# A change to a kernel

A Trainium2 kernel in raw Bass. Each change is traced through the code before it is run; then its result is given, and at the end why.

## The inputs

From the reference program:

~~~python
D_MODEL = 1024
BATCH = 1
SEQ = 256
DEPTH = 1
CHUNK = 64
HEAD_DIM = 64
N_RWKV_HEADS = 8
N_FOX_HEADS = 8
D_RWKV = N_RWKV_HEADS * HEAD_DIM
D_FOX = N_FOX_HEADS * HEAD_DIM
D_MIX = D_RWKV + D_FOX
DECAY_LORA = 64
AAA_LORA = 64
GATE_LORA = 128
R_OFF = 0
K_OFF = D_RWKV
V_OFF = 2 * D_RWKV
WD_OFF = 3 * D_RWKV
AD_OFF = WD_OFF + DECAY_LORA
GD_OFF = AD_OFF + AAA_LORA
RWKV_COLS = GD_OFF + GATE_LORA
FOX_COLS = 4 * D_FOX + N_FOX_HEADS
D_IN = RWKV_COLS + FOX_COLS
Q_BLOCK = 128
N_EXPERTS = 32
TOP_K = 4
D_EXPERT = D_MODEL
SWIGLU_ALPHA = 1.702
SWIGLU_LIMIT = 7.0
EXPERT_BLOCK = 256
NORM_EPS = 1e-6
GN_EPS = 64e-5
N_MOD = 6
kernel_name = 'hybrid_rwkv7_fox_moe_adaln_block'
_drawn_inputs = setup_inputs
def setup_inputs(seed: int = 0):
    key = jax.random.key(seed)
    ks = jax.random.split(key, 32)
    f32 = jnp.float32
    L = DEPTH
    nrm = lambda k, shape, s: jax.random.normal(k, shape, f32) * s
    gain = lambda k, shape: 1.0 + 0.05 * jax.random.normal(k, shape, f32)
    return {
        'x': nrm(ks[0], (BATCH, SEQ, D_MODEL), 1.0),
        'c': nrm(ks[1], (BATCH, D_MODEL), 1.0),
        'w_ada': nrm(ks[2], (L, D_MODEL, N_MOD * D_MODEL), D_MODEL ** -0.5),
        'b_ada': nrm(ks[3], (L, N_MOD * D_MODEL), 0.02),
        'norm1_g': gain(ks[4], (L, D_MODEL)),
        'w_in': nrm(ks[5], (L, D_MODEL, D_IN), D_MODEL ** -0.5),
        'mu_shift': jax.random.uniform(ks[6], (L, RWKV_COLS), f32),
        'w0': jax.random.uniform(ks[7], (L, D_RWKV), f32, -6.0, -1.0),
        'w2': nrm(ks[8], (L, DECAY_LORA, D_RWKV), 0.5 * DECAY_LORA ** -0.5),
        'a0': nrm(ks[9], (L, D_RWKV), 0.5),
        'a2': nrm(ks[10], (L, AAA_LORA, D_RWKV), AAA_LORA ** -0.5),
        'g2': nrm(ks[11], (L, GATE_LORA, D_RWKV), GATE_LORA ** -0.5),
        'k_k': 0.85 + nrm(ks[12], (L, D_RWKV), 0.05),
        'k_a': gain(ks[13], (L, D_RWKV)),
        'r_k': nrm(ks[14], (L, N_RWKV_HEADS, HEAD_DIM), 0.1),
        'gn_w': gain(ks[15], (L, D_RWKV)),
        'gn_b': nrm(ks[16], (L, D_RWKV), 0.02),
        'b_f': jax.random.uniform(ks[17], (L, N_FOX_HEADS), f32, 1.0, 5.0),
        'q_norm_g': gain(ks[18], (L, HEAD_DIM)),
        'k_norm_g': gain(ks[19], (L, HEAD_DIM)),
        'o_norm_g': gain(ks[20], (L, HEAD_DIM)),
        'w_out': nrm(ks[21], (L, D_MIX, D_MODEL), D_MIX ** -0.5),
        'norm2_g': gain(ks[22], (L, D_MODEL)),
        'w_router': nrm(ks[23], (L, D_MODEL, N_EXPERTS), D_MODEL ** -0.5),
        'b_router': nrm(ks[24], (L, N_EXPERTS), 0.01),
        'w_gate_up': nrm(ks[25], (L, N_EXPERTS, D_MODEL, 2 * D_EXPERT), D_MODEL ** -0.5),
        'b_gate_up': nrm(ks[26], (L, N_EXPERTS, 2 * D_EXPERT), 0.02),
        'w_down': nrm(ks[27], (L, N_EXPERTS, D_EXPERT, D_MODEL), D_EXPERT ** -0.5),
        'b_down': nrm(ks[28], (L, N_EXPERTS, D_MODEL), 0.02),
        'final_g': gain(ks[29], (D_MODEL,)),
    }
def setup_inputs(seed=0):
    import zlib
    import numpy as np
    out = dict(_drawn_inputs(seed))
    spreads = {}
    factors = {'gn_w': 2.972,
     'gn_b': 4.077,
     'q_norm_g': 4.365,
     'k_norm_g': 4.3,
     'b_router': 3.106,
     'b_gate_up': 6.822,
     'b_down': 8.0}
    for name, (base, spread) in spreads.items():
        noise = np.random.default_rng([zlib.crc32(name.encode()), seed]).standard_normal(out[name].shape)
        drawn = base * np.exp(spread * noise) if base else spread * noise
        out[name] = jnp.asarray(drawn.astype(out[name].dtype))
    for name, factor in factors.items():
        out[name] = (out[name] * factor).astype(out[name].dtype)
    return out
~~~

## The kernel

This version passes the check below. Parts that the changes do not touch are left out, as marked.

~~~python
import concourse.bass as bass
from concourse import mybir
from contextlib import ExitStack
F32 = mybir.dt.float32
F32R = mybir.dt.float32r
I32 = mybir.dt.int32
I8 = mybir.dt.int8
U32 = mybir.dt.uint32
ALU = mybir.AluOpType
ACT = mybir.ActivationFunctionType
AX = mybir.AxisListType
P = 128
D = 1024
KT = D // P
T = 256
TT = T // P
HD = 64
NH = 8
NF = NH * HD // P
NC = 512
# ... lines 21 to 23 left out
NE = 32
TOPK = 4
CT = 4
CAP = P // CT
NQ = D // CT
MAXB = T // CAP
KSTEPS = 5
NI = NE + T * TOPK // CAP
# ... lines 32 to 35 left out
NOUT = D // NC
# ... lines 37 to 40 left out
STEPS = 2 * (len(LEVELS) - 1)
SRING = 3
WO_BANK = (4, 7, 2, 3)
RING_ORDER = (1, 3, 4, 5, 2, 0)
ORDER = (12, 13, 14, 15, 4, 5, 6, 7, 0, 1, 2, 3, 8, 9, 10, 11, 16, 17, 18, 19, 20, 21, 22, 23, 28, 29, 30, 24, 25, 26, 27)
NORM_EPS = 1e-6
# ... lines 47 to 57 left out
def build(nc, x, c, w_ada, b_ada, norm1_g, w_in, mu_shift, w0, w2, a0, a2, g2, k_k, k_a, r_k, gn_w,
          gn_b, b_f, q_norm_g, k_norm_g, o_norm_g, w_out, norm2_g, w_router, b_router, w_gate_up,
          b_gate_up, w_down, b_down, final_g, out, dbg=None):
    ctx = ExitStack()
    with ctx:
        sems = {}
        def S(name):
            if name not in sems:
                sems[name] = ctx.enter_context(nc.semaphore(name))
            return sems[name]
# ... lines 68 to 81 left out
        ident = both("ident", [P, P])
        items = both("items", [1, NI + 3], I32)
        n_items = both("n_items", [1, 2], I32)
        last_item = both("last_item", [1, NE], I32)
        first_item = both("first_item", [1, NE + 1], I32)
        pos = both("pos", [P, TT, NE])
        gates = both("gates", [P, TT, NE])
        slots = both("slots", [P, CAP])
        base = both.at
# ... lines 91 to 93 left out
        aT = moe("aT", [P, 4, 2, CAP])
# ... lines 95 to 97 left out
        onehot = moe("onehot", [P, TT, CAP])
        gatehot = moe("gatehot", [P, TT, CT, CAP])
        scat = moe("scat", [P, T])
# ... lines 101 to 103 left out
        bias_i = moe("bias_i", [P, 4, 4])
        assert moe.at <= base + 25 * SLOT
        def at_slot(n, name, shape, dt=F32, off=0):
            return place(name, shape, dt, base + n * SLOT + off)[0]
# ... lines 108 to 165 left out
        ones = tail("ones", [P, P])
# ... lines 167 to 199 left out
        x1 = at_slot(4, "x1", [P, TT, D])
        gate1 = at_slot(6, "gate1", [P, D])
        shift2 = at_slot(7, "shift2", [P, D])
        scale2 = at_slot(8, "scale2", [P, D])
        n2g = at_slot(9, "n2g", [P, D])
        h2 = at_slot(10, "h2", [P, TT, D])
# ... lines 206 to 212 stand in the diff
        top8 = rt("top8", [P, TT, 8])
        idx8 = rt("idx8", [P, TT, 8], U32)
        idxf = rt("idxf", [P, TT, 8])
        texp = rt("texp", [P, TT, TOPK])
        tsum = rt("tsum", [P, TT])
        gk = rt("gk", [P, TT, TOPK, NE])
        sel = rt("sel", [P, TT, NE])
        cnt = rt("cnt", [P, NE])
        ge = rt("ge", [P, MAXB, NE])
# ... lines 222 to 235 stand in the diff
        x1q = at_slot(22, "x1q", [P, D])
        yo = at_slot(4, "yo", [P, TT, D])
        yq = at_slot(6, "yq", [P, D])
        ss3 = at_slot(7, "ss3", [P, 2])
        rs3 = at_slot(7, "rs3", [P, 2], off=64)
        mod_d = nc.dram_tensor("mod_rows", [4 * D], F32, kind="Internal").ap()
        x1_d = nc.dram_tensor("x1_rows", [T, D], F32, kind="Internal").ap()
        bank = [ctx.enter_context(nc.psum_tensor(f"bank{i}", [P, NC], F32)) for i in range(8)]
# ... lines 244 to 294 left out
        def _(sp):
            sp.dma_start(x_sb[:, :, :], x[0].rearrange("(t p) n -> p t n", p=P)).then_inc(S("x_in"), 16)
            for n, (kind, j) in enumerate(stream):
# ... lines 298 to 302 left out
                w = min(NC, src.shape[1] - j * NC)
                sp.dma_start(raw[:, slot_of(n), :, 0:w], wview(src)[:, :, j * NC:j * NC + w])\
# ... lines 305 to 307 left out
            for cc in range(EC):
                sp.wait_ge(*ring_free[RING_ORDER[cc // 2]])
                if cc < KT:
                    load_gu(sp, 0, cc, 0)
                else:
                    load_dn(sp, 0, cc - KT)
            free = {17: (S("wo_mm"), 4), 6: (S("h2_ready"), TT), 8: (S("h2_ready"), TT), 14: (S("bias_T"), 1),
                    12: (S("router_mm"), 1), 4: (S("x1_out"), 16), 0: (S("init_mm"), 1), 2: (S("moe_free"), 1)}
            for u, n in enumerate(ODD):
                sp.wait_ge(*free[n])
                load_gu(sp, 1, u, 1)
            sp.wait_ge(S("items_ready"), 5)
            with sp.Fori(0, NE // 2 - 1) as q:
                for p in range(2):
                    e = 2 * q + 1 + p
                    before = sp.value_load(last_item[0:1, bass.ds(e - 1, 1)], min_val=0, max_val=NI)
# ... lines 324 to 339 left out
            sp.dma_start(gate2, mod_d[3 * D:4 * D].partition_broadcast(P)).then_inc(S("end_in"), 16)
# ... lines 341 to 345 left out
        def _(pool):
            made = [0]
            def step(ins):
                made[0] += 1
                ins.then_inc(S("pool_step"), 1)
                pool.wait_ge(S("pool_step"), made[0])
            g = nc.gpsimd
            def keep(t, pattern, base_, mult, op=ALU.is_ge, fill=0.0):
                step(g.affine_select(out=t, in_=t, compare_op=op, fill=fill, base=base_,
                                     pattern=pattern, channel_multiplier=mult))
# ... lines 356 to 358 left out
            g.memset(ones[:, :], 1.0).then_inc(S("consts"), 1)
# ... lines 360 to 367 left out
            for half in range(2):
                rows = slice(half * HD, half * HD + HD)
# ... lines 370 to 373 left out
            g.tensor_tensor(center[:, :], center[:, :], ident[:, :], ALU.add).then_inc(S("consts"), 1)
            step(g.memset(lev[:, :, :], 0))
            step(g.memset(levT[:, :, :], 0))
            for n, m in enumerate(LEVELS):
                nb = P // (2 * m)
                for t, half, lo_, hi_ in ((lev, 0, m, 2 * m - 1), (levT, 1, 0, m - 1)):
                    v = t[:, n, :].rearrange("p (b w) -> p b w", w=2 * m)[:, :, half * m:half * m + m]
                    step(g.memset(v, 1))
                    keep(v, [[-2 * m, nb], [0, m]], -lo_, 1)
                    keep(v, [[2 * m, nb], [0, m]], hi_, -1)
            for half in range(2):
# ... lines 385 to 391 stand in the diff
                g.tensor_copy(t[:, :, :], identd[:, :].unsqueeze(1).to_broadcast([P, NU, BLK])).then_inc(S("T_ident"), 1)
            pool.wait_ge(S("y_mm"), 3)
            pool.wait_ge(S("mod_out"), 16)
            pool.dma_start(x1[:, :, :], x[0].rearrange("(t p) n -> p t n", p=P)).then_inc(S("late_in"), 16)
            for n, t in enumerate((gate1, shift2, scale2)):
                pool.dma_start(t[:, :], mod_d[n * D:(n + 1) * D].partition_broadcast(P))\
# ... lines 398 to 404 stand in the diff
            step(g.memset(stri[:, :], 1.0))
# ... lines 406 to 412 stand in the diff
            pool.wait_ge(S("x1_out"), 16)
            def weigh(i):
                e_i = pool.value_load(items[0:1, bass.ds(i + 1, 1)], min_val=0, max_val=NE - 1)
                pool.wait_ge(S("onehot_ready"), i + 1)
                if not isinstance(i, int):
                    pool.wait_ge(S("st_mm"), i)
                for t in range(TT):
                    ins = g.tensor_tensor(gatehot[:, t, :, :], onehot[:, t, :].unsqueeze(1).to_broadcast([P, CT, CAP]),
                                          gates[:, t, bass.ds(e_i, 1)].unsqueeze(2).to_broadcast([P, CT, CAP]),
                                          ALU.mult)
                ins.then_inc(S("gatehot_ready"), 1)
            pool.wait_ge(S("items_ready"), 5)
            n_it = pool.value_load(n_items[0:1, 0:1], min_val=0, max_val=NI - NE) + NE
            pool.wait_ge(S("moe_free"), 1)
# ... lines 427 to 430 left out
        def _(act_e):
# ... lines 432 to 454 left out
            for t in range(TT):
                a.activation(xsq[:, t, :], x_sb[:, t, :], ACT.Square, accum_out=ss[:, t:t + 1])\
                 .then_inc(S("ss_ready"), 1)
            act_e.wait_ge(S("ms_ready"), 1)
            a.activation(rs[:, :], ss[:, :], ACT.Sqrt).then_inc(S("rms_ready"), 1)
# ... lines 460 to 462 left out
            a.activation(first4[:, :], bank[4][:, :], ACT.Copy).then_inc(S("quarters_ready"), 1)
# ... lines 464 to 491 left out
            def root(t, cols, k):
                act_e.wait_ge(S("hms"), k)
                a.activation(t[:, 0:cols], t[:, 0:cols], ACT.Sqrt).then_inc(S("hrms"), 1)
# ... lines 495 to 523 left out
            def take_tm(n):
# ... lines 525 to 527 left out
                a.activation(dst, bank[b][:, :], ACT.Copy).then_inc(S("tm_ev"), 1)
# ... lines 529 to 537 left out
            for cc in range(TT):
                act_e.wait_ge(S("mv_mm"), cc + 1)
                a.activation(MV[:, cc, :], bank[2 + cc][:, :], ACT.Copy).then_inc(S("mv_ev"), 1)
            take_tile(23)
            root(qkinv, 2 * T, 2)
            def take_x(s):
# ... lines 544 to 546 left out
                rows = slice(0, P) if s < STEPS - 2 else slice(HD, P)
                a.activation(XT_[rows, s % 2, :], bank[4][rows, :], ACT.Copy).then_inc(S("x_ev"), 1)
# ... lines 549 to 560 left out
            def soften(h):
                act_e.wait_ge(S("smax"), h + 1)
                for t in range(TT):
                    cols = slice(0, P) if t == 0 else slice(P, 3 * P)
# ... lines 565 to 567 left out
            def take_prT(h):
# ... lines 569 to 571 left out
                a.activation(prT[:, h % 2, :], bank[5][:, 0:3 * P], ACT.Copy).then_inc(S("prT_ready"), 1)
# ... lines 573 to 579 left out
            a.activation(last8[:, :], bank[3][:, :], ACT.Copy).then_inc(S("quarters_ready"), 1)
            take_prT(3)
            for n, (dst, b) in enumerate(((TMV[:, 0, :], 4), (TMV[:, 1, :], 6), (TA[:, :], 7))):
                act_e.wait_ge(S("tx_mm"), n + 1)
                a.activation(dst, bank[b][:, :], ACT.Copy).then_inc(S("tx_ev"), 1)
# ... lines 585 to 590 left out
            a.activation(mrows[:, :], bank[3][0:NROWS, :], ACT.Copy).then_inc(S("mrows_ready"), 1)
            act_e.wait_ge(S("mrows_ready"), 1)
            act_e.dma_start(mod_d.rearrange("(r n) -> r n", n=NC), mrows[:, :]).then_inc(S("mod_out"), 16)
# ... lines 594 to 597 left out
            for t in range(2):
                act_e.wait_ge(S("y_mm"), 2 + t)
                a.activation(yT[:, 2 * t:2 * t + 2, :], bank[(7, 4)[t]][:, :].rearrange("p (m t) -> p m t", m=2),
                             ACT.Copy).then_inc(S("yT_ready"), 1)
# ... lines 602 to 606 left out
            for m in range(NF):
                act_e.wait_ge(S("sums_mm"), 13)
                i = a.activation(yT[:, m, :], bank[(7, 4)[m // 2]][:, (m % 2) * T:(m % 2) * T + T], ACT.Copy,
# ... lines 610 to 612 left out
            for t in range(2):
                a.activation(osq[:, 2 * t:2 * t + 2, :], bank[2 + t][:, :].rearrange("p (m t) -> p m t", m=2),
                             ACT.Square).then_inc(S("osq"), 1)
# ... lines 616 to 636 stand in the diff
                    act_e.wait_ge(S("scattered"), i + 1)
                a.activation(evy[:, :], bank[1][:, 0:NQ], ACT.Copy).then_inc(S("y_ev"), 1)
            def take_gu(i):
# ... lines 640 to 642 left out
                a.activation(evg[:, :], bank[0][:, :], ACT.Copy).then_inc(S("gu_ev"), 1)
            def take_xg(i):
                act_e.wait_ge(S("xg_mm"), i + 1)
                a.activation(xg[:, :], bank[3][:, 0:NQ], ACT.Copy).then_inc(S("xg_ready"), 1)
# ... lines 647 to 650 left out
            def take_scat(i):
                act_e.wait_ge(S("st_mm"), i + 1)
                act_e.wait_ge(S("scattered"), i + 1)
                a.activation(scat[:, :], bank[3][:, T:2 * T], ACT.Copy).then_inc(S("scat_ready"), 1)
# ... lines 655 to 657 left out
            def item(i):
                take_gu(i)
                take_xg(i + 1)
# ... lines 661 to 673 stand in the diff
                take_y(i - 1)
                item(i)
            take_y(n_it - 1)
            for t in range(TT):
                act_e.wait_ge(S("xo_ready"), t + 1)
                if t:
# ... lines 680 to 686 stand in the diff
            v = nc.vector
            made = [0]
            def step(ins):
                made[0] += 1
                ins.then_inc(S("dve_step"), 1)
                dve.wait_ge(S("dve_step"), made[0])
            def ts(out_, in_, s1, s2, op0, op1=None):
                return v.tensor_scalar(out_, in_, s1, s2, op0, op1) if op1 is not None \
                    else v.tensor_scalar(out_, in_, s1, None, op0)
            def stt(out_, in0, s, in1, op0, op1):
                return v.scalar_tensor_tensor(out=out_, in0=in0, scalar=s, in1=in1, op0=op0, op1=op1)
# ... lines 698 to 703 left out
            dve.wait_ge(S("ss_ready"), TT)
            ts(ss[:, :], ss[:, :], 1.0 / D, NORM_EPS, ALU.mult, ALU.add).then_inc(S("ms_ready"), 1)
            dve.wait_ge(S("rms_ready"), 1)
            step(v.reciprocal(rs[:, :], rs[:, :]))
            for t in range(TT):
                ts(x_sb[:, t, :], x_sb[:, t, :], rs[:, t:t + 1], None, ALU.mult).then_inc(S("xn_ready"), 1)
            dve.wait_ge(S("csig"), 1)
            dve.wait_ge(S("consts"), 2)
            tt(csw[:, :, CAP - 1], csil[:, :], colof('c', 0, 8), ALU.mult).then_inc(S("csw_ready"), 1)
            v.tensor_reduce(sumsel[:, :], ident[:, :].rearrange("p (q c) -> p c q", q=CT)[:, 0:NROWS, :], AX.X,
                            ALU.add).then_inc(S("csw_ready"), 1)
            dve.wait_ge(S("csw_ready"), 2)
            v.tensor_copy(hback[:, :].rearrange("p (h c) -> p h c", h=2),
                          sumsel[:, 0:2].unsqueeze(2).to_broadcast([P, 2, HD])).then_inc(S("hback_ready"), 1)
# ... lines 718 to 777 left out
            ts(kinv[:, :], bank[2][:, 0:T], 1e-24, None, ALU.max).then_inc(S("hms"), 1)
# ... lines 779 to 823 left out
            for g in range(2):
# ... lines 825 to 828 left out
                for half in range(2):
                    rows = slice(half * HD, half * HD + HD)
# ... lines 831 to 872 left out
            def weigh(h):
# ... lines 874 to 884 left out
                ts(rmax[:, h % 2, :], rmax[:, h % 2, :], -1.0, None, ALU.mult).then_inc(S("smax"), 1)
# ... lines 886 to 914 left out
            ts(yinv[:, :], bank[6][:, 0:T], 1.0 / HD, GN_EPS, ALU.mult, ALU.add).then_inc(S("hms"), 1)
            step(tt(yT[:, :, :], yT[:, :, :], g_f[:, :, :], ALU.mult))
            dve.wait_ge(S("sums_mm"), 15)
            ts(oinv[:, :], bank[5][:, 0:T], 1.0 / HD, NORM_EPS, ALU.mult, ALU.add).then_inc(S("hms"), 1)
# ... lines 919 to 928 left out
            tt(mix_r[:, :, :], yT[:, :, :], bonus[:, :, :], ALU.add).then_inc(S("mixr_ready"), 1)
            dve.wait_ge(S("sums_mm"), 19)
            for t in range(2):
                i = tt(mix_f[:, t::2, :], mix_f[:, t::2, :], pairs_of((1, 5)[t]), ALU.mult)
# ... lines 933 to 960 stand in the diff
            for t in range(TT):
                i = v.max(top8[:, t, :], logits[:, t, :])
            step(i)
# ... lines 964 to 1009 stand in the diff
                    self.i, self.at = i, {}
                def step(self, name, ins):
                    self.at[name] = len(self.at) + 1
                    ins.then_inc(S("item_step"), 1)
                def wait(self, name):
                    dve.wait_ge(S("item_step"), self.i * K + self.at[name])
            def select(i):
                e_i = dve.value_load(items[0:1, bass.ds(i + 1, 1)], min_val=0, max_val=NE - 1)
                for t in range(TT):
                    ins = ts(onehot[:, t, :], slots[:, :], pos[:, t, bass.ds(e_i, 1)], None, ALU.is_equal)
                ins.then_inc(S("onehot_ready"), 1)
            def pick_tokens(i, body):
                body.step("slots", ts(slots[:, :], slots[:, :], float(CAP), None, ALU.add))
                body.wait("slots")
# ... lines 1024 to 1031 left out
            def join(i, body):
# ... lines 1033 to 1036 left out
                tt(ups[:, :, :, :], turned[:, :, 2:4, :],
                   bias_i[:, :, 2:4].unsqueeze(3).to_broadcast([P, 4, 2, CAP]), ALU.add).then_inc(S("tr_ev"), 1)
            def act(i, body):
                body.wait("gate")
                ts(gated[:, :, :, :], gated[:, :, :, :], LIMIT, None, ALU.min).then_inc(S("gate_ready"), 1)
                dve.wait_ge(S("tr_ev"), i + 2)
# ... lines 1043 to 1048 left out
                tt(aT[:, :, :, :], sig[:, :, :, :], ups[:, :, :, :], ALU.mult).then_inc(S("aT_ready"), 1)
            def item(i):
                body = Body(i)
                pick_tokens(i, body)
                pick_bias(i, body)
# ... lines 1054 to 1060 stand in the diff
                item(i)
            dve.wait_ge(S("end_in"), 16 * 3)
            dve.wait_ge(S("scattered"), n_it + 1)
            for t in range(TT):
                for half in range(NOUT):
                    cols = slice(half * NC, (half + 1) * NC)
                    i = tt(yo[:, t, cols], bank[4 + 2 * t + half][:, :], gate2[:, cols], ALU.mult)
                step(i)
# ... lines 1069 to 1075 stand in the diff
        @block.tensor
        def _(pe):
            mm, tr = nc.tensor.matmul, nc.tensor.transpose
            pe.wait_ge(S("consts"), 1)
            pe.wait_ge(S("rows_in"), 16 * NROWDMA)
            tr(bank[5][:, 0:NROW], rowv[:, :], ident[0:NROW, 0:NROW]).then_inc(S("rowsT"), 1)
# ... lines 1082 to 1125 left out
            def back_heads(src, at, banks, before):
                for half in range(2):
                    for t in range(2):
                        m = 2 * half + t
                        rows = slice(m * CAP, (m + 1) * CAP)
# ... lines 1131 to 1139 left out
            for q in range(6):
                if q >= 3:
                    pe.wait_ge(S("lora_ev"), q - 2)
                for t in range(2):
                    m = 2 * (q % 2) + t
                    o = bank[5 + q % 3][:, t * T:(t + 1) * T]
                    cols = slice(m * P, (m + 1) * P)
# ... lines 1147 to 1215 left out
            for g in range(2):
                for n in range(GU8):
                    for half in range(2):
                        rows = slice(half * HD, half * HD + HD)
# ... lines 1220 to 1226 left out
            def level_x(s):
# ... lines 1228 to 1231 left out
                for n in range(GU8):
                    u = GU8 * g + n
                    for half in range(2):
                        rows = slice(half * HD, half * HD + HD)
# ... lines 1236 to 1242 left out
            def level_t(s):
# ... lines 1244 to 1246 left out
                for n in range(GU8):
                    u = GU8 * g + n
                    at = slice(n * BLK, (n + 1) * BLK)
                    if whole:
                        for half in range(2):
                            rows = slice(half * HD, half * HD + HD)
                            mm(bank[6][rows, at], TdT[rows, u, :], XT_[rows, s % 2, at], start=True, stop=True)
                        for half in range(2):
                            rows = slice(half * HD, half * HD + HD)
# ... lines 1256 to 1287 left out
            def scores(h):
                m, rows = tile_of(h)
# ... lines 1290 to 1306 left out
            def attend(h):
                m, rows = tile_of(h)
# ... lines 1309 to 1315 left out
            def apply_t(n):
                cc, rhs, b = ((0, MV[:, 0, :], 4), (1, MV[:, 1, :], 6), (1, A0t[:, :], 7))[n]
                for h in range(NH):
                    cols = slice(h * HD, (h + 1) * HD)
# ... lines 1320 to 1322 left out
            def apply_rest(n):
                cc, rhs, b = ((0, MV[:, 0, :], 4), (1, MV[:, 1, :], 6), (1, A0t[:, :], 7))[n]
                pe.wait_ge(S("tx_half"), n + 1)
                for h in range(NH):
                    cols = slice(h * HD, (h + 1) * HD)
                    i = mm(bank[b][HD:P, cols], TdT[HD:P, cc * NH + h, :], rhs[HD:P, cols], start=False, stop=h == NH - 1)
                i.then_inc(S("tx_mm"), 1)
            def outputs(u, last_):
                cc, h = u // NH, u % NH
                m, rows = tile_of(h)
# ... lines 1333 to 1357 left out
            mm(bank[3][0:NROWS, :], ident[0:NROWS, 0:NROWS], brows[:, :], start=False, stop=True).then_inc(S("mod_mm"), 1)
            turn_probs(4)
            pe.wait_ge(S("tx_ev"), 1)
            for h in range(NH):
                m, rows = tile_of(h)
# ... lines 1363 to 1368 left out
            for h in range(NH):
                m, rows = tile_of(h)
# ... lines 1371 to 1387 left out
            for u in range(NH, NU):
                m, rows = tile_of(u % NH)
# ... lines 1390 to 1403 left out
            head_sums(osq, 5)
            pe.wait_ge(S("inv_ready"), 3)
            back_heads(yinv, 0, (6, 0), 15)
# ... lines 1407 to 1413 stand in the diff
                    i = mm(bank[WO_BANK[n]][:, :], src, raw[:, slot_of(where[('out', j)]), 4 * part + k, :],
                           start=part == 0 and k == 0, stop=part == 1 and k == 3)
                return i
            pe.wait_ge(S("mixr_ready"), 1)
            for n in range(4):
                if n == 2:
                    pe.wait_ge(S("mixf_ready"), 1)
# ... lines 1421 to 1461 stand in the diff
                    pe.wait_ge(S("xT_ready"), i)
                    pe.wait_ge(S("scat_ready"), i)
                for t in range(TT):
                    for j in range(CT):
                        g = mm(bank[3][j * CAP:(j + 1) * CAP, 0:NQ], onehot[:, t, :],
                               h2[:, t, j * NQ:(j + 1) * NQ], start=t == 0, stop=t == TT - 1)
                g.then_inc(S("xg_mm"), 1)
            def turn_tokens(i):
                pe.wait_ge(S("xg_ready"), i + 1)
                for b in range(NQ // P):
                    g = tr(bank[3][:, b * P:(b + 1) * P], xg[:, b * P:(b + 1) * P], ident[:, :])
                g.then_inc(S("xT_mm"), 1)
# ... lines 1474 to 1480 left out
            def gate_up(i, u, p, q):
                pe.wait_ge(S(f"gu_loaded{u}_{p}"), 16 * (q + 1))
                if u == 0:
                    pe.wait_ge(S("xT_ready"), i + 1)
                    pe.wait_ge(S("gu_ev"), i + 1)
# ... lines 1486 to 1489 left out
            def down(i, e):
                pe.wait_ge(S("aT_ready"), i + 2)
                pe.wait_ge(S("y_ev"), i + 2)
# ... lines 1493 to 1500 left out
            def turn(i):
                pe.wait_ge(S("gu_ev"), i + 2)
                pe.wait_ge(S("tr_ev"), i + 1)
# ... lines 1504 to 1506 left out
            def scatter(i):
                pe.wait_ge(S("y_ev"), i + 3)
                pe.wait_ge(S("scat_ready"), i + 2)
# ... lines 1510 to 1513 left out
            def scatter_part(part, last_):
                for j in range(CT):
                    t = (j + part) % TT
                    rows = slice(j * CAP, (j + 1) * CAP)
# ... lines 1518 to 1528 stand in the diff
                    e, first = 2 * q + p, after
                    after = pe.value_load(first_item[0:1, bass.ds(e + 1, 1)], min_val=0, max_val=NI)
                    with pe.Fori(first, after) as i:
                        gate_up(i, 0, p, q)
                        before = pe.value_load(items[0:1, bass.ds(i, 1)], min_val=0, max_val=NE - 1)
# ... lines 1534 to 1565 left out
~~~

## The check

Each version is built for the chip and then run in the instruction-level simulator with its race detector on. The run must end, and the outputs must be finite and agree with the reference within bounds. A version can fail by a data race, a semaphore race, a deadlock, NaN or inf, wrong values, a read of memory that it has not written, or a refusal by the build. The simulator fills memory that was never written with NaN and refuses most reads of bytes that still belong to an earlier tile.

## Change 1, to the kernel above

~~~diff
--- before.py
+++ after.py
@@ -206,7 +206,7 @@
         h2T = at_slot(12, "h2T", [P, KT, T])
         bgu = at_slot(14, "bgu", [NE, 2 * D])
         wr = at_slot(0, "wr", [P, KT, NE])
-        bdn = at_slot(1, "bdn", [NE, D])
+        bdn = at_slot(1, "bdn", [P, D])
         rt = Region(base + 2 * SLOT)
         brt = rt("brt", [P, NE])
         logits = rt("logits", [P, TT, NE])
@@ -222,14 +222,15 @@
         nblk = rt("nblk", [P, NE])
         binc = rt("binc", [P, NE])
         bexc = rt("bexc", [P, NE])
-        gT = rt("gT", [NE, T])
+        gT = rt("gT", [P, T])
         stri = rt("stri", [P, P])
         iota_e = rt("iota_e", [P, NE])
-        iota_i = rt("iota_i", [1, NI + 3])
-        icmp = at_slot(19, "icmp", [1, NI + 3, NE])
+        iota_p = rt("iota_p", [P, 1])
+        icmp = rt("icmp", [P, NE])
+        least = rt("least", [P, MAXB])
         biasT = at_slot(16, "biasT", [P, NE, 4, 4])
         xtmp = at_slot(19, "xtmp", [P, TT, NC])
-        isum = rt("isum", [1, NI + 3])
+        isum = rt("isum", [P, 1])
         ss2 = rt("ss2", [P, 2])
         rs2 = rt("rs2", [P, 2])
         assert rt.at <= base + 4 * SLOT
@@ -385,7 +386,7 @@
                 rows = slice(half * HD, half * HD + HD)
                 step(g.tensor_copy(levd[rows, :, :], lev[rows, 0:len(LEVELS) - 1, rows]))
                 step(g.tensor_copy(levdT[rows, :, :], levT[rows, 0:len(LEVELS) - 1, rows]))
-            g.iota(slots[:, :], pattern=[[1, CAP]], base=0, channel_multiplier=0,
+            g.iota(slots[:, :], pattern=[[1, CAP]], base=1, channel_multiplier=0,
                    allow_small_or_imprecise_dtypes=True).then_inc(S("consts"), 1)
             g.memset(LR[:, :, :, :], 0.0).then_inc(S("LR_zero"), 1)
             for t in (Td, TdT):
@@ -398,7 +399,8 @@
                     .then_inc(S("late_in"), 16)
             pool.dma_start(n2g[:, :], norm2_g[0].partition_broadcast(P)).then_inc(S("late_in"), 16)
             pool.dma_start(wr[:, :, :], wview(w_router[0])).then_inc(S("late2_in"), 16)
-            pool.dma_start(bdn[:, :], b_down[0]).then_inc(S("late2_in"), 16)
+            for q in range(CT):
+                pool.dma_start(bdn[q * NE:(q + 1) * NE, :], b_down[0]).then_inc(S("late2_in"), 16)
             pool.dma_start(brt[:, :], b_router[0].partition_broadcast(P)).then_inc(S("late2_in"), 16)
             pool.wait_ge(S("mixf_ready"), 1)
             pool.dma_start(bgu[:, :], b_gate_up[0]).then_inc(S("late2_in"), 16)
@@ -406,7 +408,10 @@
             keep(stri[:, :], [[1, P]], -1, -1)
             g.iota(iota_e[:, :], pattern=[[1, NE]], base=0, channel_multiplier=0,
                    allow_small_or_imprecise_dtypes=True).then_inc(S("late_consts"), 1)
-            g.iota(iota_i[:, :], pattern=[[1, NI + 3]], base=-1, channel_multiplier=0,
+            step(g.iota(least[:, :], pattern=[[CAP, MAXB]], base=0, channel_multiplier=0,
+                        allow_small_or_imprecise_dtypes=True))
+            g.memset(least[:, 0:1], -1.0).then_inc(S("late_consts"), 1)
+            g.iota(iota_p[:, :], pattern=[[0, 1]], base=-1, channel_multiplier=1,
                    allow_small_or_imprecise_dtypes=True).then_inc(S("late_consts"), 1)
             pool.wait_ge(S("x1_ready"), 4)
             pool.dma_start(x1_d.rearrange("(t p) n -> p t n", p=P), x1[:, :, :]).then_inc(S("x1_out"), 16)
@@ -616,21 +621,26 @@
             root(yinv, T, 3)
             root(oinv, T, 4)
             for t in range(TT):
-                act_e.wait_ge(S("x1_ready"), 3 + t)
+                act_e.wait_ge(S("x1_ready"), 2 * t + 2)
                 if t:
                     act_e.wait_ge(S("ss_ready"), TT + t)
                 a.activation(x1q[:, :], x1[:, t, :], ACT.Square, accum_out=ss2[:, t:t + 1])\
                  .then_inc(S("ss_ready"), 1)
-            act_e.wait_ge(S("ms_ready"), 2)
-            a.activation(rs2[:, :], ss2[:, :], ACT.Sqrt).then_inc(S("rms_ready"), 1)
-            for n in range(4):
-                act_e.wait_ge(S("h2_T"), n + 1)
-                a.activation(h2T[:, 2 * n:2 * n + 2, :], bank[2 + n][:, :].rearrange("p (k t) -> p k t", k=2),
+                act_e.wait_ge(S("ms_ready"), 2 + t)
+                a.activation(rs2[:, t:t + 1], ss2[:, t:t + 1], ACT.Sqrt).then_inc(S("rms_ready"), 1)
+                if t == 0:
+                    for n in range(2):
+                        act_e.wait_ge(S("h2_T"), n + 1)
+                        a.activation(h2T[:, 4 * n:4 * n + 4, 0:P], bank[n][:, :].rearrange("p (k t) -> p k t", k=4),
+                                     ACT.Copy).then_inc(S("h2T_ready"), 1)
+            for n in range(2):
+                act_e.wait_ge(S("h2_T"), n + 3)
+                a.activation(h2T[:, 4 * n:4 * n + 4, P:T], bank[2 + n][:, :].rearrange("p (k t) -> p k t", k=4),
                              ACT.Copy).then_inc(S("h2T_ready"), 1)
             act_e.wait_ge(S("tdiff"), 1)
             a.activation(texp[:, :, :], texp[:, :, :], ACT.Exp).then_inc(S("texp_ready"), 1)
             act_e.wait_ge(S("gT_mm"), 1)
-            a.activation(gT[:, :], bank[3][0:NE, 0:T], ACT.Copy).then_inc(S("gT_ready"), 1)
+            a.activation(gT[:, :], bank[3][:, 0:T], ACT.Copy).then_inc(S("gT_ready"), 1)
             def take_y(i):
                 act_e.wait_ge(S("dn_mm"), 4 * (i + 1) + 4)
                 if not isinstance(i, int) or i >= 0:
@@ -661,13 +671,13 @@
                 take_xT(i + 1)
                 take_scat(i)
                 sigmoid(i)
-            act_e.wait_ge(S("items_ready"), 5)
-            n_it = act_e.value_load(n_items[0:1, 0:1], min_val=0, max_val=NI - NE) + NE
             act_e.wait_ge(S("moe_free"), 1)
-            act_e.wait_ge(S("init_mm"), 1)
             act_e.wait_ge(S("x1_out"), 16)
             take_xg(0)
             take_xT(0)
+            act_e.wait_ge(S("init_mm"), 1)
+            act_e.wait_ge(S("items_ready"), 5)
+            n_it = act_e.value_load(n_items[0:1, 0:1], min_val=0, max_val=NI - NE) + NE
             take_y(-1)
             item(0)
             with act_e.Fori(1, n_it) as i:
@@ -680,7 +690,7 @@
                     act_e.wait_ge(S("ss_ready"), 2 * TT + t)
                 a.activation(yq[:, :], yo[:, t, :], ACT.Square, accum_out=ss3[:, t:t + 1])\
                  .then_inc(S("ss_ready"), 1)
-            act_e.wait_ge(S("ms_ready"), 3)
+            act_e.wait_ge(S("ms_ready"), 4)
             a.activation(rs3[:, :], ss3[:, :], ACT.Sqrt).then_inc(S("rms_ready"), 1)
         @block.vector
         def _(dve):
@@ -933,28 +943,38 @@
             i.then_inc(S("mixf_ready"), 1)
             dve.wait_ge(S("late_in"), 16 * 5)
             step(stt(scale2[:, :], scale2[:, :], 1.0, n2g[:, :], ALU.add, ALU.mult))
-            for j in range(NOUT):
-                for t in range(TT):
-                    n = 2 * j + t
-                    cols = slice(j * NC, (j + 1) * NC)
-                    dve.wait_ge(S("wo_mm"), n + 1)
-                    step(tt(xtmp[:, t, :], bank[WO_BANK[n]][:, :], gate1[:, cols], ALU.mult))
-                    tt(x1[:, t, cols], x1[:, t, cols], xtmp[:, t, :], ALU.add).then_inc(S("x1_ready"), 1)
-            dve.wait_ge(S("ss_ready"), 2 * TT)
-            ts(ss2[:, :], ss2[:, :], 1.0 / D, NORM_EPS, ALU.mult, ALU.add).then_inc(S("ms_ready"), 1)
-            dve.wait_ge(S("rms_ready"), 2)
-            step(v.reciprocal(rs2[:, :], rs2[:, :]))
-            for t in range(TT):
-                step(stt(h2[:, t, :], x1[:, t, :], rs2[:, t:t + 1], scale2[:, :], ALU.mult, ALU.mult))
-                tt(h2[:, t, :], h2[:, t, :], shift2[:, :], ALU.add).then_inc(S("h2_ready"), 1)
+            def add_mix(n):
+                t, j = n // 2, n % 2
+                cols = slice(j * NC, (j + 1) * NC)
+                dve.wait_ge(S("wo_mm"), n + 1)
+                step(tt(xtmp[:, j, :], bank[WO_BANK[n]][:, :], gate1[:, cols], ALU.mult))
+                tt(x1[:, t, cols], x1[:, t, cols], xtmp[:, j, :], ALU.add).then_inc(S("x1_ready"), 1)
+            def scale_rows(t):
+                dve.wait_ge(S("x1_ready"), 2 * t + 2)
+                step(tt(h2[:, t, :], x1[:, t, :], scale2[:, :], ALU.mult))
+                dve.wait_ge(S("ss_ready"), TT + 1 + t)
+                ts(ss2[:, t:t + 1], ss2[:, t:t + 1], 1.0 / D, NORM_EPS, ALU.mult, ALU.add).then_inc(S("ms_ready"), 1)
+                dve.wait_ge(S("rms_ready"), 2 + t)
+                step(v.reciprocal(rs2[:, t:t + 1], rs2[:, t:t + 1]))
+            def shift_rows(t):
+                stt(h2[:, t, :], h2[:, t, :], rs2[:, t:t + 1], shift2[:, :], ALU.mult, ALU.add)\
+                    .then_inc(S("h2_ready"), 1)
+            add_mix(0)
+            add_mix(1)
+            scale_rows(0)
+            add_mix(2)
+            shift_rows(0)
+            add_mix(3)
+            scale_rows(1)
+            shift_rows(1)
             dve.wait_ge(S("bias_T"), 1)
             bT = bank[7][:, :].rearrange("p (s e) -> p s e", e=NE)
             for j in range(4):
                 i = ts(biasT[:, :, :, j].rearrange("p e b -> p b e"), bT[:, 4 * j:4 * j + 4, :], float(j // 2),
                        None, ALU.add)
             i.then_inc(S("biasT_ready"), 1)
-            dve.wait_ge(S("late2_in"), 16 * 4)
-            dve.wait_ge(S("late_consts"), 2)
+            dve.wait_ge(S("late2_in"), 16 * 7)
+            dve.wait_ge(S("late_consts"), 3)
             dve.wait_ge(S("router_mm"), 1)
             step(tt(logits[:, :, :], bank[6][:, 0:TT * NE].rearrange("p (t e) -> p t e", t=TT),
                     brt[:, :].unsqueeze(1).to_broadcast([P, TT, NE]), ALU.add))
@@ -964,46 +984,51 @@
             for t in range(TT):
                 i = v.max_index(idx8[:, t, :], top8[:, t, :], logits[:, t, :])
             step(i)
-            v.tensor_copy(idxf[:, :, :], idx8[:, :, :])
+            step(v.tensor_copy(idxf[:, :, :], idx8[:, :, :]))
             tt(texp[:, :, :], top8[:, :, 0:TOPK], top8[:, :, 0:1].to_broadcast([P, TT, TOPK]), ALU.subtract)\
                 .then_inc(S("tdiff"), 1)
+            for t in range(TT):
+                i = tt(gk[:, t, :, :], iota_e[:, :].unsqueeze(1).to_broadcast([P, TOPK, NE]),
+                       idxf[:, t, 0:TOPK].unsqueeze(2).to_broadcast([P, TOPK, NE]), ALU.is_equal)
+            step(i)
+            v.tensor_reduce(sel[:, :, :], gk[:, :, :, :].rearrange("p t k e -> p t e k"), AX.X, ALU.add)\
+                .then_inc(S("sel_ready"), 1)
             dve.wait_ge(S("texp_ready"), 1)
             step(v.tensor_reduce(tsum[:, :], texp[:, :, :], AX.X, ALU.add))
             step(v.reciprocal(tsum[:, :], tsum[:, :]))
             step(tt(texp[:, :, :], texp[:, :, :], tsum[:, :].unsqueeze(2).to_broadcast([P, TT, TOPK]), ALU.mult))
             for t in range(TT):
-                for k in range(TOPK):
-                    i = ts(gk[:, t, k, :], iota_e[:, :], idxf[:, t, k:k + 1], texp[:, t, k:k + 1],
-                           ALU.is_equal, ALU.mult)
+                i = tt(gk[:, t, :, :], gk[:, t, :, :],
+                       texp[:, t, :].unsqueeze(2).to_broadcast([P, TOPK, NE]), ALU.mult)
             step(i)
-            step(v.tensor_reduce(gates[:, :, :], gk[:, :, :, :].rearrange("p t k e -> p t e k"), AX.X, ALU.add))
-            ts(sel[:, :, :], gates[:, :, :], 0.0, None, ALU.is_gt).then_inc(S("sel_ready"), 1)
+            v.tensor_reduce(gates[:, :, :], gk[:, :, :, :].rearrange("p t k e -> p t e k"), AX.X, ALU.add)\
+                .then_inc(S("sel_ready"), 1)
+            v.memset(aT[:, :, :, :], 0.0).then_inc(S("aT_ready"), 1)
+            v.memset(scat[:, :], 0.0).then_inc(S("scat_ready"), 1)
+            v.memset(bias_i[:, :, :], 0.0).then_inc(S("moe_free"), 1)
             dve.wait_ge(S("rank_mm"), 1)
-            step(v.tensor_copy(cnt[:, :], bank[2][:, 2 * NE:3 * NE]))
-            for j in range(MAXB):
-                i = ts(ge[:, j, :], cnt[:, :], float(CAP * j), None, ALU.is_gt if j else ALU.is_ge)
-            step(i)
+            step(tt(ge[:, :, :], bank[2][:, 2 * NE:3 * NE].unsqueeze(1).to_broadcast([P, MAXB, NE]),
+                    least[:, :].unsqueeze(2).to_broadcast([P, MAXB, NE]), ALU.is_gt))
             step(v.tensor_reduce(nblk[:, :], ge[:, :, :].rearrange("p j e -> p e j"), AX.X, ALU.add))
             step(v.tensor_tensor_scan(binc[:, :], ones[:, 0:NE], nblk[:, :], 0.0, ALU.mult, ALU.add))
             step(tt(bexc[:, :], binc[:, :], nblk[:, :], ALU.subtract))
-            step(ts(bexc[:, :], bexc[:, :], float(CAP), None, ALU.mult))
-            step(tt(pos[:, :, :], bank[2][:, 0:TT * NE].rearrange("p (t e) -> p t e", t=TT),
-                    bexc[:, :].unsqueeze(1).to_broadcast([P, TT, NE]), ALU.add))
+            step(stt(pos[:, :, :], bexc[:, :].unsqueeze(1).to_broadcast([P, TT, NE]), float(CAP),
+                     bank[2][:, 0:TT * NE].rearrange("p (t e) -> p t e", t=TT), ALU.mult, ALU.add))
             step(stt(pos[:, :, :], pos[:, :, :], 1.0, sel[:, :, :], ALU.add, ALU.mult))
-            step(ts(pos[:, :, :], pos[:, :, :], -1.0, None, ALU.add))
-            step(tt(icmp[:, :, :], binc[0:1, :].unsqueeze(1).to_broadcast([1, NI + 3, NE]),
-                    iota_i[:, :].unsqueeze(2).to_broadcast([1, NI + 3, NE]), ALU.is_le))
-            step(v.tensor_reduce(isum[:, :], icmp[:, :, :], AX.X, ALU.add))
-            ts(items[:, :], isum[:, :], float(NE - 1), None, ALU.min).then_inc(S("items_ready"), 1)
+            for t in range(TT):
+                i = ts(onehot[:, t, :], slots[:, :], pos[:, t, 0:1], None, ALU.is_equal)
+            i.then_inc(S("onehot_ready"), 1)
+            step(ts(icmp[:, :], binc[:, :], iota_p[:, 0:1], None, ALU.is_le))
+            step(v.tensor_reduce(isum[:, :], icmp[:, :], AX.X, ALU.add))
+            ts(isum[:, :], isum[:, :], float(NE - 1), None, ALU.min).then_inc(S("sel_ready"), 1)
             ts(last_item[:, :], binc[0:1, :], -1.0, None, ALU.add).then_inc(S("items_ready"), 1)
             ts(n_items[:, :], binc[0:1, NE - 1:NE].to_broadcast([1, 2]), float(-NE), None, ALU.add).then_inc(S("items_ready"), 1)
             v.memset(first_item[:, 0:1], 0).then_inc(S("items_ready"), 1)
             v.tensor_copy(first_item[:, 1:NE + 1], binc[0:1, :]).then_inc(S("items_ready"), 1)
+            dve.wait_ge(S("rank_mm"), 2)
+            v.tensor_copy(items[:, :], bank[2][0:1, 3 * P:3 * P + NI + 3]).then_inc(S("items_ready"), 1)
             dve.wait_ge(S("items_ready"), 5)
             dve.wait_ge(S("biasT_ready"), 1)
-            v.memset(aT[:, :, :, :], 0.0).then_inc(S("aT_ready"), 1)
-            v.memset(scat[:, :], 0.0).then_inc(S("scat_ready"), 1)
-            v.memset(bias_i[:, :, :], 0.0).then_inc(S("moe_free"), 1)
             K = KSTEPS
             class Body:
                 def __init__(self, i):
@@ -1054,7 +1079,6 @@
                 join(i, body)
                 act(i, body)
                 assert len(body.at) == K
-            select(0)
             n_it = dve.value_load(n_items[0:1, 0:1], min_val=0, max_val=NI - NE) + NE
             item(0)
             with dve.Fori(1, n_it) as i:
@@ -1069,7 +1093,7 @@
                 tt(yo[:, t, :], yo[:, t, :], x1e[:, t * D:(t + 1) * D], ALU.add).then_inc(S("xo_ready"), 1)
             dve.wait_ge(S("ss_ready"), 3 * TT)
             ts(ss3[:, :], ss3[:, :], 1.0 / D, NORM_EPS, ALU.mult, ALU.add).then_inc(S("ms_ready"), 1)
-            dve.wait_ge(S("rms_ready"), 3)
+            dve.wait_ge(S("rms_ready"), 4)
             step(v.reciprocal(rs3[:, :], rs3[:, :]))
             for t in range(TT):
                 stt(yo[:, t, :], yo[:, t, :], rs3[:, t:t + 1], fg, ALU.mult, ALU.mult).then_inc(S("out_ready"), 1)
@@ -1407,7 +1431,7 @@
             pe.wait_ge(S("inv_ready"), 4)
             back_heads(oinv, 0, (1, 5), 17)
             def mix_out(n, part):
-                j, t = n // 2, n % 2
+                t, j = n // 2, n % 2
                 pe.wait_ge(*loaded(where[('out', j)]))
                 for k in range(4):
                     src = (mix_r, mix_f)[part][:, k, t * P:(t + 1) * P]
@@ -1421,41 +1445,46 @@
                 mix_out(n, 0)
             for n in range(4):
                 mix_out(n, 1).then_inc(S("wo_mm"), 1)
-            pe.wait_ge(S("late2_in"), 16 * 4)
+            pe.wait_ge(S("late2_in"), 16 * 7)
             pe.wait_ge(S("x1_ready"), 2)
             for s in range(16):
                 i = tr(bank[7][:, s * NE:(s + 1) * NE], bgu[:, pairs(s % 4, s // 4 * NC)], ident[0:NE, 0:NE])
             i.then_inc(S("bias_T"), 1)
-            pe.wait_ge(S("h2_ready"), TT)
-            for n in range(4):
-                for k in (2 * n, 2 * n + 1):
-                    for t in range(TT):
-                        i = tr(bank[2 + n][:, (k % 2) * T + t * P:(k % 2) * T + (t + 1) * P],
-                               h2[:, t, k * P:(k + 1) * P], ident[:, :])
-                i.then_inc(S("h2_T"), 1)
-            pe.wait_ge(S("h2T_ready"), 4)
             for t in range(TT):
+                pe.wait_ge(S("h2_ready"), t + 1)
+                for n in range(2):
+                    for k in range(4):
+                        i = tr(bank[2 * t + n][:, k * P:(k + 1) * P], h2[:, t, (4 * n + k) * P:(4 * n + k + 1) * P],
+                               ident[:, :])
+                    i.then_inc(S("h2_T"), 1)
                 for k in range(KT):
+                    if k % 4 == 0:
+                        pe.wait_ge(S("h2T_ready"), 2 * t + k // 4 + 1)
                     i = mm(bank[6][:, t * NE:(t + 1) * NE], h2T[:, k, t * P:(t + 1) * P], wr[:, k, :],
                            start=(k == 0), stop=(k == KT - 1))
             i.then_inc(S("router_mm"), 1)
             pe.wait_ge(S("sel_ready"), 1)
-            pe.wait_ge(S("late_consts"), 2)
+            pe.wait_ge(S("late_consts"), 3)
+            mm(bank[2][:, 2 * NE:3 * NE], ones[:, :], sel[:, 0, :], start=True, stop=False)
+            mm(bank[2][:, 2 * NE:3 * NE], ones[:, :], sel[:, 1, :], start=False, stop=True)
             mm(bank[2][:, 0:NE], stri[:, :], sel[:, 0, :], start=True, stop=True)
             mm(bank[2][:, NE:2 * NE], ones[:, :], sel[:, 0, :], start=True, stop=False)
-            mm(bank[2][:, NE:2 * NE], stri[:, :], sel[:, 1, :], start=False, stop=True)
-            mm(bank[2][:, 2 * NE:3 * NE], ones[:, :], sel[:, 0, :], start=True, stop=False)
-            mm(bank[2][:, 2 * NE:3 * NE], ones[:, :], sel[:, 1, :], start=False, stop=True)\
+            mm(bank[2][:, NE:2 * NE], stri[:, :], sel[:, 1, :], start=False, stop=True)\
                 .then_inc(S("rank_mm"), 1)
+            pe.wait_ge(S("sel_ready"), 2)
             for t in range(TT):
-                i = tr(bank[3][0:NE, t * P:(t + 1) * P], gates[:, t, :], ident[:, :])
+                for q in range(CT):
+                    i = mm(bank[3][q * NE:(q + 1) * NE, t * P:(t + 1) * P], gates[:, t, :], ident[:, :],
+                           start=True, stop=True)
             i.then_inc(S("gT_mm"), 1)
             pe.wait_ge(S("gT_ready"), 1)
             pe.wait_ge(S("biasT_ready"), 1)
             for t in range(TT):
                 for half in range(NOUT):
-                    mm(bank[4 + 2 * t + half][:, :], gT[:, t * P:(t + 1) * P], bdn[:, half * NC:(half + 1) * NC],
-                       start=True, stop=False).then_inc(S(("gu_ev", "y_ev", "tr_ev", "init_mm")[2 * t + half]), 1)
+                    q = 2 * t + half
+                    rows = slice(q * NE, (q + 1) * NE)
+                    mm(bank[4 + q][:, :], gT[rows, t * P:(t + 1) * P], bdn[rows, half * NC:(half + 1) * NC],
+                       start=True, stop=False).then_inc(S(("gu_ev", "y_ev", "tr_ev", "init_mm")[q]), 1)
             def gather(i):
                 pe.wait_ge(S("onehot_ready"), i + 1)
                 if not isinstance(i, int):
@@ -1518,11 +1547,13 @@
                     o = bank[4 + 2 * t + j // 2][:, (j % 2) * NQ:(j % 2 + 1) * NQ]
                     g = mm(o, scat[rows, t * P:(t + 1) * P], evy[rows, :], start=False, stop=last_)
                 return g
+            pe.wait_ge(S("moe_free"), 1)
+            gather(0)
+            pe.wait_ge(S("sel_ready"), 3)
+            mm(bank[2][0:1, 3 * P:4 * P], isum[:, 0:1], ident[:, :], start=True, stop=True).then_inc(S("rank_mm"), 1)
+            turn_tokens(0)
             pe.wait_ge(S("items_ready"), 5)
             n_it = pe.value_load(n_items[0:1, 0:1], min_val=0, max_val=NI - NE) + NE
-            pe.wait_ge(S("moe_free"), 1)
-            gather(0)
-            turn_tokens(0)
             with pe.Fori(0, NE // 2) as q:
                 after = pe.value_load(first_item[0:1, bass.ds(2 * q, 1)], min_val=0, max_val=NI)
                 for p in range(2):
~~~

### Trace

1. Hunks in order.
 - Buffers: `bdn`, `gT` and `isum` grow to 128 partitions; `icmp` moves from slot 19 into `rt`; `iota_p` and `least` are new in `rt`.
 - Pool: `slots` base goes 0 to 1; `bdn` is loaded four times; `least` and `iota_p` are built (`late_consts` 3, `late2_in` 7).
 - Scalar: norm and h2T evacuation go per token tile; `gT` copies 128 rows; `take_xg(0)`, `take_xT(0)` come before the `items_ready` wait.
 - Vector: `add_mix`/`scale_rows`/`shift_rows`; routing is rewritten; the memsets ending in `moe_free` move before `rank_mm`; `items` comes from bank 2; `select(0)` goes.
 - Tensor: `mix_out` order, transposes per tile, rank order, init in four row strips, `gather(0)` early, a new matmul for `items`.

2. Do the positions still match? Before, an unselected token had pos -1 and slots were 0..31. Now `(pos+1)*sel` gives 0 when unselected and 1.. when selected, and slots are 1..32, stepping by CAP. The shift is the same on both sides.

3. Is item 0 always expert 0, as `pos[:, t, 0:1]` assumes? `least` is -1, 32, 64, ..., so `cnt > -1` is always true and nblk is at least 1. Then `items[1]` counts binc <= 0, which is 0. Yes.

4. `items`: partition p of `isum` counts binc <= p-1, capped at 31. The matmul with lhsT [128,1] and `ident` lays it along columns 384..511 of bank 2, partition 0. NI = 32 + 1024/32 = 64, so 67 columns are read. binc is equal on all partitions because the counts come from `ones`. `step(stt(pos...))`, the last earlier read of bank 2, finishes before `sel_ready` 3, so this write follows that read. Values agree.

5. Counters. `late2_in`: wr, four bdn, brt, bgu = 7. `late_consts`: iota_e, memset, iota_p = 3. `ms_ready` and `rms_ready` are 1 before, then 2, 3, then 4 at the end. `ss_ready` waits are TT+1+t = 3, 4. `items_ready`: last_item, n_items, memset, first_item, items = 5. `sel_ready`: sel, gates, isum = 3, all from one engine. All match.

6. Can the per-tile norm lock up? Scalar's Square for t=0 waits for `x1_ready` 2, from `add_mix(1)`. `scale_rows(0)` waits for `ss_ready` 3 and `rms_ready` 2, which come from that Square and Sqrt. Scalar then waits for `h2_T` 2, which needs `h2_ready` 1 from `shift_rows(0)`; before it stands only `add_mix(2)`, on `wo_mm` 3. Tensor's bias transposes need `x1_ready` 2 and `late2_in`. The chain advances.

7. Banks. Tile 0 of h2 goes to banks 0 and 1, whose last shown reader (the mix_f product on bank 1) comes before `mixf_ready`. Tile 1 goes to banks 2 and 3, read by `add_mix(2)` and `add_mix(3)` before `h2_ready` 2. Router output in bank 6 is two sequential groups. The first rank group ends before the next start in bank 2. The Trainium skill says that different row tiles must not write one bank at once; the four init strips use banks 4, 5, 6 and 7, one each. bank 7 is held by `biasT_ready`.

8. The moved memsets: what is underneath? `aT`, `scat` and `bias_i` lie in `moe`, whose start is left out. `xtmp` (slot 19) and `x1q` (slot 22) are finished by `x1_ready` 4 and `ss_ready` 4, and `icmp` no longer lives at slot 19. So the memset bytes appear safe.

9. Who else waits for `moe_free`? The removed order was: wait `items_ready` 5, wait `biasT_ready`, memsets, `moe_free`. On the sync engine the unchanged table reads `2: (S("moe_free"), 1)`, `0: (S("init_mm"), 1)`, followed by `sp.wait_ge(*free[n])` and `load_gu(sp, 1, u, 1)`. Slot 2 is where `rt = Region(base + 2 * SLOT)` begins, bounded by `base + 4 * SLOT`. x1 of 8 KiB spans slots 4 and 5, so a slot is 4 KiB. A gate-up chunk of 2*D floats would be 8 KiB, two slots, which fits keys 0, 2, 4, 6, 8, 12, 14, 17. The load at n = 2 thus overwrites `rt`. `load_gu` itself is left out, but it stands behind the explicit wait.

10. Before, `moe_free` came after every `rt` use. Now vector raises it and only then runs `dve.wait_ge(S("rank_mm"), 1)`, `ge`, `nblk`, `binc`, `bexc`, `pos` (reading `sel`), `icmp`, `isum`, `last_item`, `n_items`, `first_item`. Tensor also reads `isum` for the `items` matmul, and `stri` and `sel` for the rank. All of `least`, `ge`, `binc`, `icmp`, `isum` and `iota_p` are in `rt`.

11. Does another wait of the sync engine cover them? The order of `ODD` is left out, so take the best case: slot 2 last. The queue has then passed `wo_mm`, `h2_ready`, `bias_T`, `router_mm`, `x1_out`, `init_mm` and `moe_free`. The latest is `init_mm`, after `gT_ready`. It follows the rank matmuls on tensor, so `stri`, `sel` as tensor reads them, and `gT` are covered. But `init_mm` needs only `sel_ready` 2, `gT_ready` and `biasT_ready`; vector's chain after `rank_mm` 1 is in none of these. The sync engine's own `items_ready` wait comes only after the loop over `ODD`.

12. Sample timing: `rank_mm` rises, vector starts about a dozen dependent operations; tensor does eight small matmuls, scalar one copy, tensor four matmuls, and `init_mm` rises. The sync DMA into slots 2 and 3 can then start while vector still reads `binc`, or before tensor reads `isum`. Nothing orders the two sides in any interleaving.

13. Remaining places: the early `gather(0)` needs `onehot_ready` 1 and `moe_free`; bank 3 is free after `gT_ready`. Pool's `weigh` still waits for `items_ready` 5, so `gates` is done. No second fault appears.

14. The arithmetic, counts and banks hold. The unordered pair is the sync engine's load into slots 2–3, released by the early `moe_free`, against vector's and tensor's later use of the `rt` routing buffers. It is present on every schedule, so the race detector should report it before any wrong routing value reaches an output.

Verdict before the run: it fails with a data race (chance of passing: 6 in 100).

### Result

The version failed with a data race.

~~~text
RaceCondition: Single-core race (core 0)
WRITE(odd7_206) without proper synchronization with prior op READ(iota_p_186) which is DVE instruction #276, but this WRITE is only synchronized with DVE instructions through #267. The current op is SDMA packets on HWDGE queue of SP (qSPDynamicHW) engines 0,1,2,3,4,5,6,7,8,9,10,11,12,13,14,15 (#42 on engine 0).
Prior Instruction I-1677 : DVE TensorScalarPtr out=[dt.float32@icmp_187_set:[[32, 128], [1, 32]]] in=[dt.float32@binc_181_set:[[32, 128], [1, 32]], dt.float32@iota_p_186_set:[[1, 128], [1, 1]]] op0=AluOpType.is_le reverse0=False op1=AluOpType.bypass reverse1=False apply_transpose=False is_tensor_scalar_addr=False is_scalar_tensor_tensor=False is_tensor_tensor_scan=False negate_second_output=False  update:S[dve_step]++1
Current Instruction I-292 :  SP DMACopy wait:S[moe_free]>=1 out=[dt.float32@odd7_206_set:[[2048, 128], [1, 2048]]] in=[dt.float32@in_w_gate_up_set+3932160:[[2048, 128], [1, 2048]]] queue=qSPDynamicHW mode=Copy oob_is_err=True cce_op=AluOpType.bypass single_packet=False ant_dge_precooked=True  update:S[gu_loaded7_1]+=16
~~~

## Trying a fix

Steps 9 to 12 hold: `odd7_206` is the slot 2 load released by `moe_free`, and #276 reads `iota_p_186` and `binc_181` after synced #267. The load needs the routing chain's end; `items_ready` 5 supplies it and keeps `gather(0)` early.

~~~diff
--- before.py
+++ after.py
@@ -314,5 +314,5 @@
                     load_dn(sp, 0, cc - KT)
             free = {17: (S("wo_mm"), 4), 6: (S("h2_ready"), TT), 8: (S("h2_ready"), TT), 14: (S("bias_T"), 1),
-                    12: (S("router_mm"), 1), 4: (S("x1_out"), 16), 0: (S("init_mm"), 1), 2: (S("moe_free"), 1)}
+                    12: (S("router_mm"), 1), 4: (S("x1_out"), 16), 0: (S("init_mm"), 1), 2: (S("items_ready"), 5)}
             for u, n in enumerate(ODD):
                 sp.wait_ge(*free[n])
~~~

The fifth `items_ready` follows every vector use of `rt`, and through `rank_mm` 2 also tensor's read of `isum`. No printed step toward it needs the slot 2 load, and the sync engine waits for the same count right after `ODD`, so a deadlock is unlikely. The remaining risk is a hidden fault in the item loop, where left-out lines use the early memsets and the shifted slots. Chance of passing: 86 in 100.

The patched version passed the check.

The run confirms that `items_ready` 5 closes the race; the patched version was not run on a chip. It is a cure: the load now waits for vector's last use of `rt` and for tensor's read of `isum`. Beyond that it waits only for the copy into `items`, which lies outside `rt`. The early memsets and `gather(0)` stay. The cause says "Steps 9 to 12 hold", but one sentence of step 10 is false: `moe_free` never covered tensor's read of `gT`.

## Why change 1 failed

The Trainium skill gives the rule: engines run in parallel and synchronise only through semaphores. A count therefore releases only what was ordered before its increment.

In the passing kernel `moe_free` came after the `items_ready` wait, hence after vector's routing reads. Tensor's read of `gT` was covered by `init_mm`. The change raises `moe_free` before vector waits for `rank_mm`, so the load into slot 2 is no longer ordered after the reads of `binc` and `iota_p`.

A chip is exposed too, since the DMA can overwrite routing data still to be read; not run there.

The trace in hindsight. The first forecast, a data race, was right. Steps 9 to 11 decided it, apart from one sentence of step 10.

Step 10 is false in "Before, `moe_free` came after every `rt` use": `gT` is also in `rt`, and tensor's init matmuls read it. Those were followed by `init_mm`, not `moe_free`.

Step 8 rests on the left-out placement of `moe`, step 9 on the left-out `load_gu`, step 11 on the left-out order of `ODD`. The message settles two of these: the load fills 2048 floats per partition, and its `u` of 7 makes slot 2 the last of eight entries, so the queue has passed `init_mm` before it.

The patched version passed with the one wait changed, so the run brought out no second fault.

To carry over. When an increment is moved earlier on its engine, list every waiter on that semaphore, unchanged ones included, and check which buffers each waiter releases against all reads and writes that now follow the increment and that no other wait of that waiter covers.
